# A change to a kernel

A Trainium2 kernel in raw Bass. Each change is traced through the code before it is run; then its result is given, and at the end why.

## The inputs

From the reference program:

~~~python
D_MODEL = 1024
BATCH = 1
SEQ = 512
DEPTH = 1
EPS = 1e-6
D_MIX = D_MODEL
GLA_HEADS = 4
GLA_DK = 64
GLA_DV = 128
GLA_WIDTH = GLA_HEADS * GLA_DV
GLA_QK_WIDTH = GLA_HEADS * GLA_DK
GLA_GATE_RANK = 16
GLA_GATE_NORMALIZER = 16.0
GLA_CHUNK = 64
SSD_HEADS = 8
SSD_HEAD_DIM = 64
SSD_WIDTH = SSD_HEADS * SSD_HEAD_DIM
SSD_GROUPS = 2
SSD_STATE = 64
SSD_CONV = 4
SSD_CHUNK = 128
SSD_BC_WIDTH = SSD_GROUPS * SSD_STATE
SSD_CONV_DIM = SSD_WIDTH + 2 * SSD_BC_WIDTH
IN_SIZES = (GLA_QK_WIDTH, GLA_QK_WIDTH, GLA_WIDTH, GLA_GATE_RANK, GLA_WIDTH,
            SSD_WIDTH, SSD_CONV_DIM, SSD_HEADS)
IN_TOTAL = (2 * GLA_QK_WIDTH + 2 * GLA_WIDTH + GLA_GATE_RANK
            + SSD_WIDTH + SSD_CONV_DIM + SSD_HEADS)
PEER_HEADS = 8
PEER_KEYS = 128
PEER_EXPERTS = PEER_KEYS * PEER_KEYS
PEER_TOPK = 16
PEER_DQ = 256
PEER_HALF = PEER_DQ // 2
PEER_BLOCK = 128
DEPTH_2 = 2
CHUNK = 64
N_A_LAYERS = DEPTH_2 // 2
N_B_LAYERS = DEPTH_2 - N_A_LAYERS
GMLP_BLOCK = 128
LN_EPS = 1e-5
def setup_inputs(seed=0):
    out = dict(first_inputs(seed))
    for name, value in second_inputs(seed + 1).items():
        if name != "x":
            out[name + "_2"] = value
    return out
def setup_inputs(seed=0):
    import zlib
    import numpy as np
    out = dict(_drawn_inputs(seed))
    spreads = {}
    factors = {'gla_norm_w': 3.313,
     'a_ln_b_2': 6.16,
     'ssd_conv_b': 3.333,
     'ssd_norm_w': 4.134,
     'norm_ffn_w': 3.382}
    for name, (base, spread) in spreads.items():
        noise = np.random.default_rng([zlib.crc32(name.encode()), seed]).standard_normal(out[name].shape)
        drawn = base * np.exp(spread * noise) if base else spread * noise
        out[name] = jnp.asarray(drawn.astype(out[name].dtype))
    for name, factor in factors.items():
        out[name] = (out[name] * factor).astype(out[name].dtype)
    return out
~~~

## The kernel

This version passes the check below. Parts that the changes do not touch are left out, as marked.

~~~python
import numpy as np
import concourse.bass as bass
from concourse import mybir
from contextlib import ExitStack
F32 = mybir.dt.float32
F32R = mybir.dt.float32r
I32 = mybir.dt.int32
U32 = mybir.dt.uint32
BF16 = mybir.dt.bfloat16
F16 = mybir.dt.float16
ALU = mybir.AluOpType
ACT = mybir.ActivationFunctionType
AX = mybir.AxisListType
T = 512
SP = 128
ND = T - SP
BW = 64
NB = ND // BW
NR = ND - 2 * BW
NL = 6
V_ORDER = list(range(128 - NL, 128)) + list(range(128 - NL))
EPS = 1e-6
LN_EPS = 1e-5
NEG = -3.0e38
GSCALE = 32768.0
COLS = {}
_n = 0
for _name, _k in (("mix", 8), ("ffn", 8), ("fin", 8), ("g2", 64), ("kv", 8), ("glab", 2), ("glan", 1),
                  ("cw", 24), ("cb", 6), ("dskip", 4), ("ssdn", 4), ("dtb", 1), ("alog", 1)):
    COLS[_name] = _n
    _n += _k
NVEC = _n
IN_A, IN_V, IN_Z, IN_G, W_OUT, W_Q, W_U, W_V = 0, 11, 15, 19, 23, 31, 47, 175
A_V, A_U, A_O, F0, W_K, W_V2, W_Q2, W_O2, F1, NT = 303, 311, 319, 327, 391, 399, 407, 415, 423, 487
LIN = (0, 1, 2, 3, 4)
XS = {"in": "DDDDDDDD", "out": "DDDDDDDD", "q": 16 * "D", "av": "DDDDDDDD", "ao": "DPPDPDPD", "up0": 16 * "D",
      "k": 16 * "D", "q2": "DDDDDDDD", "o2": "PPPPPPDD", "up1": 16 * "D"}
SUMS = (("in", 8), ("s0", 2), ("s1", 2), ("q", 8), ("fin", 8), ("av", 8),
        ("mo", 8), ("up0", 8), ("f0", 8), ("k", 8), ("o2", 8), ("up1", 8), ("f1", 8))
KEPT = ("in", "av", "up0", "k", "up1")
HALVED = ("q", "mo", "f0", "o2", "f1")
HALF = (slice(0, 256), slice(256, 512))
FIRST_SUMMED = ("q", "mo", "f0", "o2", "f1")
FIRST_ALL = ("q", "mo", "f0", "o2", "f1")
ALL_SUMMED = ("in", "s0", "s1", "fin", "av", "up0", "k", "up1")
class Counts:
    def __init__(self, i, n, sq, add, sb, rs, kept, spr, hf):
        self.i, self.n, self.sq, self.add, self.sb, self.rs, self.kept, self.spr = i, n, sq, add, sb, rs, kept, spr
        self.hf = hf
def sum_counts():
    out, i, sq, add, sb, rs, kept, spr, hf = {}, 0, 0, 0, 0, 0, 0, 0, 0
# ... lines 52 to 58 stand in the diff
def build_program(nc, A, out):
    ctx = ExitStack()
    def sb(name, shape, dt=F32, scope=None):
        return (scope or ctx).enter_context(nc.sbuf_tensor(name, shape, dt))
    def sem(name):
        return ctx.enter_context(nc.semaphore(name))
    N = sum_counts()
    gA = nc.dram_tensor("gA_scratch", (128, 128, ND), F32, kind="Internal").ap()
    acD = nc.dram_tensor("ac_scratch", (8, T), F32, kind="Internal").ap()
    gG = nc.dram_tensor("gG_scratch", (NB - 2, 128, 128, BW), F32, kind="Internal").ap()
    hT = sb("hT", [128, 8, T])
    operand = ExitStack()
    Xh = sb("Xh", [128, 8, T], F32R, scope=operand)
    Xl = sb("Xl", [128, 8, T], F32R, scope=operand)
    operand.close()
    rows_ = ExitStack()
    vgt = sb("vg", [128, 4, 1024], scope=rows_)
    vat = sb("va", [128, 8, 512], scope=rows_)
    rows_.close()
    under = sb("under", [128, 2, 8, T])
    wraw = sb("wraw", [128, 4, 1024])
    wh = sb("wh", [128, 4, 1024], F32R)
    wl = sb("wl", [128, 4, 1024], F32R)
    tmpb = sb("tmpb", [128, 4, T])
    sqb = sb("sqb", [128, 2, T])
    sqdg = sb("sqdg", [128, 2, T])
    sqacc, dg = sqdg[:, 0, :], sqdg[:, 1, :]
    rsb = sb("rsb", [128, 3, T])
    rst4 = sb("rst4", [128, 3, 4])
    fing = sb("fing", [128, 8])
    ident = sb("ident", [128, 128])
    ones = sb("ones", [128, 128])
    iota = sb("iota", [128, 128])
    vec = sb("vec", [128, NVEC])
    warmb = sb("warmb", [128, 1])
    epsc = sb("epsc", [128, 1])
    leps = sb("leps", [128, 1])
    ps = [ctx.enter_context(nc.psum_tensor(f"ps{i}", [128, T], F32)) for i in range(8)]
    RS, RS4 = rsb[:, 2, :], rst4[:, 2, :]
    mixer = ExitStack()
    xs = sb("xs", [128, 6, T], scope=mixer)
    zs = sb("zs", [128, 4, T], scope=mixer)
    acT_ = sb("acT", [8, T], scope=mixer)
    ea1 = sb("ea1", [8, 1], scope=mixer)
    tri = sb("tri", [128, 128], scope=mixer)
    gmask = sb("gmask", [128, 128], I32, scope=mixer)
    qT = sb("qT", [128, 2, T], scope=mixer)
    kT = sb("kT", [128, 2, T], scope=mixer)
    GE = sb("GE", [128, 4, T], scope=mixer)
    eGl = sb("eGl", [128, 2, 8], scope=mixer)
    kendt = sb("kendt", [128, 4, 256], scope=mixer)
    gss = sb("gss", [128, 4, 4], scope=mixer)
    Xd = sb("Xd", [128, 4, T], scope=mixer)
    Ss = sb("Ss", [128, 4, 256], scope=mixer)
    scm = sb("scm", [128, 2, T], scope=mixer)
    ead = sb("ead", [128, 4, 4], scope=mixer)
    dtt = sb("dtt", [128, 4, 8], scope=mixer)
    act_ = sb("actok", [128, 4, 8], scope=mixer)
    dte = sb("dte", [128, 4, 8], scope=mixer)
    vt = sb("vt", [128, 4, T], scope=mixer)
    Sg = sb("Sg", [128, 2, 8, 128], scope=mixer)
    gs = sb("gs", [128, 4, T], scope=mixer)
    Xw, Bt = vt[:, 0:3, :], vt[:, 3, 0:384].rearrange("p (c n) -> p c n", n=128)
    LT = Sg[:, :, :, :].rearrange("p a c v -> p (a c v)").rearrange("p (h t) -> p h t", t=T)
    ce = gs
    misc = kendt[:, 0:2, :].rearrange("p a t -> p (a t)")
    gsq = kendt[:, :, :].rearrange("p a t -> p (a t)").rearrange("p (b t) -> p b t", t=T)
    gmf = kendt[:, 3, 0:128]
    w2 = dg[:, 0:256]
    mixer.close()
# ... lines 129 to 183 left out
    fo = sb("fo", [128, 8, T], scope=ff)
# ... lines 185 to 212 left out
    s_half = sem("s_half")
# ... lines 214 to 251 left out
    freed = {}
    def bank_free(pe, b):
        if b in freed:
            pe.wait_ge(*freed[b])
# ... lines 256 to 269 left out
    B_AU, B_AO = lin_banks(8), lin_banks(10)
    B_FU = {0: lin_banks(5) + [6, 5] + lin_banks(25), 1: None}
    B_FD = {0: lin_banks(18), 1: None}
    B_K = lin_banks(5) + [6, 5] + lin_banks(1)
    B_Q2 = [3] + [7] * 7
    B_O2 = [7, 2, 3, 0, 1, 4, 3, 0, 1, 2]
    B_FU[1], B_FD[1] = lin_banks(5) + [6, 5] + lin_banks(25), lin_banks(18)
    B_TOK = [[6, 7, 0, 1], [2, 3, 4, 5]]
    B_V2 = [[b for b in range(4) if b != B_K[7]] + [b for b in range(4) if b == B_K[7]], [7, 4, 5, 6]]
    def pe_linear(pe, tile0, ms, banks, x, done, xh=None, xl=None, kcs=8, t0=0, each=None, first=(),
                  beside=None, late=None, soon=False):
        xh, xl = xh or Xh, xl or Xl
        per = kcs // 8
        i = 0
        while i < len(ms):
            group = list(first) if i == 0 and first else [ms[i]]
            for g in group:
                bank_free(pe, banks[g])
            halves = i == 0 and per == 1 and x is not None and len(x) == 16
            if halves:
                first_halves(pe, tile0, group, banks, x, beside, late, soon)
            for q in range(0 if halves else per):
                for g in group:
                    pe.wait_ge(s_wl, tile0 + per * g + q + 1)
                for k in range(8):
                    kc = 8 * q + k
                    if i == 0 and x is not None:
                        pe.wait_ge(*x[kc])
                    for g in group:
                        s = (tile0 + per * g + q) % 4
                        cs = slice(k * 128, k * 128 + 128)
                        mm = three(pe, ps[banks[g]][:, t0:T], wh[:, s, cs], wl[:, s, cs], xh[:, kc, t0:T],
                                   xl[:, kc, t0:T], kc == 0, kc == kcs - 1)
                        if k == 7:
                            mm.then_inc(s_wuse, 1)
                    if each is not None:
                        each(group[-1], kc)
            if halves and late is not None:
                group.append(late)
            for g in group:
                freed[banks[g]] = done(g)
            i += len(group)
    SOON = ({3: (0, 1, 2)}, {1: (5,), 3: (6,), 5: (7,)})
    def first_halves(pe, tile0, group, banks, x, beside, late, soon):
        def chunk(g, hf, kc):
            ts, w, cs = HALF[hf], (tile0 + g) % 4, slice(kc * 128, kc * 128 + 128)
            if hf == 0 and kc == 0:
                pe.wait_ge(s_wl, tile0 + g + 1)
            mm = three(pe, ps[banks[g]][:, ts], wh[:, w, cs], wl[:, w, cs], Xh[:, kc, ts], Xl[:, kc, ts], kc == 0, kc == 7)
            if hf and kc == 7:
                mm.then_inc(s_wuse, 1)
        for hf in range(2):
            if hf and late is not None:
                if not soon:
                    bank_free(pe, banks[late])
                for k in (3, 4) if soon else (0, 1):
                    chunk(late, 0, k)
            for kc in range(8):
                pe.wait_ge(*x[8 * hf + kc])
                for g in group:
                    chunk(g, hf, kc)
                if hf == 0 and beside and kc in beside:
                    beside[kc](pe)
                if soon:
                    if (hf, kc) == (0, 3):
                        bank_free(pe, banks[late])
                    for k in SOON[hf].get(kc, ()):
                        chunk(late, 0, k)
                elif hf and late is not None and kc < 6:
                    chunk(late, 0, kc + 2)
# ... lines 340 to 352 stand in the diff
                    if hf == 0 and kc % 8 == 0:
# ... lines 354 to 368 stand in the diff
            s = n % 4
            pe.wait_ge(s_wl, n + 1)
            for k in range(2):
                kc = 2 * q + k
                if half == 0:
                    pe.wait_ge(*x[kc])
                for tc in range(4):
                    ts = slice(tc * 128, tc * 128 + 128)
                    ws = slice(k * 512, k * 512 + 512)
                    if kc == 0:
                        bank_free(pe, banks[tc])
                    mm = three(pe, ps[banks[tc]][:, :], Xh[:, kc, ts], Xl[:, kc, ts], wh[:, s, ws], wl[:, s, ws],
                               kc == 0, kc == 7)
                    if (k, tc) == (1, 3):
                        mm.then_inc(s_wuse, 1)
                    if (kc, tc) in beside:
                        beside[kc, tc](pe)
            if q == 3:
                for tc in range(4):
                    freed[banks[tc]] = done(tc)
            if each is not None:
                each(q)
    def sum_square(act, name, c, src, hf=None):
        a, ts = N[name], slice(0, T) if hf is None else HALF[hf]
        if c == 0:
            act.wait_ge(s_sum, a.i)
            act.activation(sqacc[:, :], src, ACT.Square).then_inc(s_sq, 1)
        else:
            if c >= 3:
                act.wait_ge(s_add, a.add + c - 2)
            act.activation(sqb[:, (a.sb + c - 1) % 2, ts], src, ACT.Square).then_inc(s_sq, 1)
    def sum_add(dve, name, c):
        a = N[name]
        k = a.add + c - 1
        dve.wait_ge(s_sq, a.sq + c + 1)
        dve.wait_ge(s_add, k)
        dve.tensor_tensor(sqacc[:, :], sqacc[:, :], sqb[:, (a.sb + c - 1) % 2, :], ALU.add).then_inc(s_add, 1)
    def first_half_add(dve, name):
        a, ts = N[name], HALF[0]
        for c in (6, 7) if name in FIRST_ALL else (6,):
            dve.wait_ge(s_sq, a.sq + c + 1)
            dve.wait_ge(s_add, a.add + c - 1)
            dve.tensor_tensor(sqacc[:, ts], sqacc[:, ts], sqb[:, (a.sb + c - 1) % 2, ts], ALU.add).then_inc(s_add, 1)
    def blocks_of(hf):
        return range(4) if hf is None else range(2 * hf, 2 * hf + 2)
    def root_pe(pe, name, b, hf=None, at=None):
        a, k = N[name], hf or 0
        if at is None or 0 in at:
            bank_free(pe, b)
        parts = [sqacc, sqb[:, (a.sb + a.n - 2) % 2, :]]
        if name in ALL_SUMMED or (hf == 0 and name in FIRST_ALL):
            parts = parts[:1]
            pe.wait_ge(s_add, a.add + a.n - 1)
        elif hf is None:
            pe.wait_ge(s_add, a.add + a.n - 2)
            pe.wait_ge(s_sq, a.sq + a.n)
        else:
            summed = hf == 0 and name in FIRST_SUMMED
            if not summed:
                parts.append(sqb[:, (a.sb + a.n - 3) % 2, :])
            pe.wait_ge(s_add, a.add + a.n - 3 + summed)
            pe.wait_ge(s_sq, a.sq + a.n + 2 * hf)
        for c in blocks_of(hf) if at is None else at:
            cs = slice(c * 128, c * 128 + 128)
            for p, part in enumerate(parts):
                mm = pe.matmul(ps[b][:, c:c + 1], part[:, cs], ones[:, 0:1], start=p == 0, stop=p == len(parts) - 1)
        if at is None or 3 in at:
            mm.then_inc(s_sum, 1)
            freed[b] = (s_root, a.i + k + 1)
    def root_beside(pe, name, b):
        return lambda m, kc: root_pe(pe, name, b, at=(2 * kc - 8, 2 * kc - 7)) if kc in (4, 5) else None
    def root_act(act, name, b, scale, hf=None):
        a, cs = N[name], slice(blocks_of(hf)[0], blocks_of(hf)[-1] + 1)
        act.wait_ge(s_sum, a.i + (hf or 0) + 1)
        act.activation(rst4[:, a.rs, cs], ps[b][:, cs], ACT.Sqrt, bias=epsc[:, 0:1], scale=scale).then_inc(s_root, 1)
    def root_dve(dve, name, hf=None):
        a, cs = N[name], slice(blocks_of(hf)[0], blocks_of(hf)[-1] + 1)
        dve.wait_ge(s_root, a.i + (hf or 0) + 1)
        dve.reciprocal(rst4[:, a.rs, cs], rst4[:, a.rs, cs]).then_inc(s_rec, 1)
    def spread_pe(pe, name, b, read, hf=None):
        a = N[name]
# ... lines 450 to 454 left out
        freed[b] = read
    def spread_keep_dve(dve, name, b):
        a = N[name]
# ... lines 458 to 477 left out
    def fold_hi(act, name, c, w, i0, hf=None):
        ts = slice(0, T) if hf is None else HALF[hf]
        act.activation(Xh[:, c, ts], hT[:, c, ts], ACT.Identity, scale=weight(w, i0 + c)).then_inc(s_xh, 1)
    def fold_lo(dve, name, c, w, i0, hf=None):
        ts, e = slice(0, T) if hf is None else HALF[hf], c + 8 * (hf or 0)
# ... lines 483 to 587 left out
    def turn_dt_pe(pe):
# ... lines 589 to 597 left out
        freed[b] = (s_sd, 2)
    def last_sums_pe(pe):
# ... lines 600 to 604 left out
        freed[b] = (s_sx, 2)
    def turn_b_pe(pe):
# ... lines 607 to 612 left out
        freed[b] = (s_sx, 4)
    def turn_x_pe(pe, tc):
# ... lines 615 to 620 left out
        freed[b] = (s_xd, 2 * tc + 1)
    def ssd_scores_pe(pe):
# ... lines 623 to 625 left out
        for c in range(4):
            cs = slice(c * 128, c * 128 + 128)
            for g in range(2):
                p = slice(64 * g, 64 * g + 64)
                mm = pe.matmul(ps[b[g]][:, cs], xs[p, 4, cs], xs[p, 5, cs], start=True, stop=True)
        mm.then_inc(s_xp, 1)
        for g in range(2):
            freed[b[g]] = (s_scm, g + 1)
    def ssd_states_pe(pe):
        pe.wait_ge(s_sx, 4)
        for c in range(3):
# ... lines 637 to 643 left out
            freed[b] = (s_ss2, 2 * c + 1)
    def ssd_pair_pe(pe, m):
        b, p = AUX[f"y{m}"], slice(64 * (m // 2), 64 * (m // 2) + 64)
# ... lines 647 to 652 left out
        for c in range(4):
            cs = slice(c * 128, c * 128 + 128)
            for i in range(2):
                h, op = 2 * m + i, slice(64 * i, 64 * i + 64)
                mm = pe.matmul(ps[b][op, cs], Xd[:, c, h * 64:(h + 1) * 64], LT[:, h % 4, cs], start=True, stop=(c == 0))
            for i in range(2):
                j, op = (2 * m + i) % 4, slice(64 * i, 64 * i + 64)
# ... lines 660 to 662 left out
        freed[b] = (s_yz, m + 1)
    def gla_turn_pe(pe):
        pe.wait_ge(s_gd, 6)
        for k in range(2):
            b = AUX[f"kt{k}"]
            bank_free(pe, b)
            for i in range(2):
                ts = slice((2 * k + i) * 128, (2 * k + i) * 128 + 128)
# ... lines 671 to 673 left out
            freed[b] = (s_kt, k + 1)
    def gla_scores_pe(pe):
        for m in range(2):
# ... lines 677 to 679 left out
            for tc in range(4):
                ts = slice(tc * 128, tc * 128 + 128)
                for i in range(2):
                    p = slice(64 * i, 64 * i + 64)
                    mm = pe.matmul(ps[b[i]][:, ts], kT[p, m, ts], qT[p, m, ts], start=True, stop=True)
            mm.then_inc(s_kp, 1)
            for i in range(2):
                freed[b[i]] = (s_ac, 2 * m + i + 1)
    def gla_states_pe(pe, tc):
# ... lines 689 to 693 left out
        for m in range(2):
            for q in range(2):
                for i in range(len(b)):
                    r = slice(64 * i, 64 * i + 64)
# ... lines 698 to 701 left out
        for i in range(len(b)):
            freed[b[i]] = (s_st, 2 * (2 * tc + i) + 2)
    def gla_use_pe(pe, tc):
        b = (AUX[f"u{tc}0"], AUX[f"u{tc}1"])
        ts = slice(tc * 128, tc * 128 + 128)
# ... lines 707 to 711 left out
        for m in range(2):
            ms = slice(m * 128, m * 128 + 128)
# ... lines 714 to 716 left out
            for i in range(2):
                c = 2 * tc + i
                for q in range(2):
                    p = slice(64 * q, 64 * q + 64)
# ... lines 721 to 723 left out
        for q in range(2):
            freed[b[q]] = (s_gr, 4 * tc + 3 + q)
    def gla_back_pe(pe, tc):
# ... lines 727 to 732 left out
        freed[b] = XL["out"][tc]
    def in_pe(pe):
# ... lines 735 to 737 left out
        def done(g):
            return (s_in, g + 1)
        def project(g):
            pe_linear(pe, IN_A, [g], B_INA, None, done)
        def project_z(m, each=None):
            pe_linear(pe, IN_Z, [m], B_TOK4, None, lambda g: (s_in, 12 + g), each=each)
        def within_v(q):
# ... lines 745 to 747 left out
            elif q == 1:
                ssd_scores_pe(pe)
            elif q == 2:
# ... lines 751 to 761 left out
        for c, gs in ((0, (0, 1)), (1, (0, 1)), (0, (2,)), (1, (2,)), *((c, (0, 1, 2)) for c in range(2, 8))):
            pe.wait_ge(*XL["in"][c])
            for g in gs:
                pe.wait_ge(s_wl, IN_A + g + 1)
                cs = slice(c * 128, c * 128 + 128)
                mm = three(pe, ps[B_INA[g]][:, :], wh[:, g, cs], wl[:, g, cs], Xh[:, c, :], Xl[:, c, :], c == 0, c == 7)
                if c == 7:
                    mm.then_inc(s_wuse, 1)
                    freed[B_INA[g]] = done(g)
# ... lines 771 to 777 left out
        for m in range(2):
# ... lines 779 to 782 left out
            freed[b] = (s_ga, 2 * m + 1)
# ... lines 784 to 814 left out
    def lt_act(act, h):
# ... lines 816 to 818 left out
        for c in range(4):
            cs = slice(c * 128, c * 128 + 128)
# ... lines 821 to 841 left out
    def in_act(act):
# ... lines 843 to 890 left out
        for g in range(2):
            p = slice(64 * g, 64 * g + 64)
# ... lines 893 to 979 left out
    def gate_sums_dve(dve, m):
# ... lines 981 to 984 left out
        for c in range(8):
            cs = slice(c * 64, c * 64 + 64)
# ... lines 987 to 1038 left out
    def ssd_norm_dve(dve, g):
        name = f"s{g}"
        a = N[name]
# ... lines 1042 to 1060 left out
    def in_dve(dve):
# ... lines 1062 to 1101 left out
        for c in range(4):
            cs = slice(c * 128, c * 128 + 128)
# ... lines 1104 to 1201 left out
        for tc in range(4):
            ts = slice(tc * 128, tc * 128 + 128)
            dve.wait_ge(s_xh, XH["out"][tc])
            dve.scalar_tensor_tensor(out=Xl[:, 0:4, ts], in0=ps[FT[tc]][:, :].rearrange("p (h t) -> p h t", h=4),
                                     scalar=col("glan"), in1=Xh[:, 0:4, ts].bitcast(F32), op0=ALU.mult,
                                     op1=ALU.subtract).then_inc(XL["out"][tc][0], 1)
    s_ho = sem("s_ho")
    def out_pe(pe):
        def part(g, n, kc):
            if n == 0:
                pe.wait_ge(s_wl, W_OUT + g + 1)
                bank_free(pe, B_OUT[g])
            s, cs = (W_OUT + g) % 4, slice(kc * 128, kc * 128 + 128)
            mm = three(pe, ps[B_OUT[g]][:, :], wh[:, s, cs], wl[:, s, cs], Xh[:, kc, :], Xl[:, kc, :], n == 0, n == 7)
            if n == 7:
                mm.then_inc(s_wuse, 1)
                freed[B_OUT[g]] = (s_ho, g + 1)
        chunks = (4, 5, 6, 7, 0, 1, 2, 3)
        for n in range(4):
            pe.wait_ge(*XL["out"][chunks[n]])
            part(0, n, chunks[n])
        for n in range(4):
            for g in (1, 2):
                part(g, n, chunks[n])
            if n == 2:
                gla_back_pe(pe, 0)
                gla_back_pe(pe, 1)
        gla_back_pe(pe, 2)
        gla_back_pe(pe, 3)
        for n in range(4):
            part(3, n, chunks[n])
        pe.wait_ge(*XL["out"][3])
        for n in range(4, 8):
            for g in range(3):
                part(g, n, chunks[n])
        for n in range(4, 8):
            part(3, n, chunks[n])
        pe_linear(pe, W_OUT, [4, 5], B_OUT, None, lambda g: (s_ho, g + 1))
        last_halves(pe, "q", W_OUT, B_OUT, lambda g: (s_ho, g + 1), q_read)
    def q_read(hf):
        return s_xt, XTK["q", 8 * hf + 7] + 1
    def second_root(name, read, root=1, spread=5):
        return {root: lambda pe: root_pe(pe, name, 5, 1), spread: lambda pe: spread_pe(pe, name, 7, read(1), 1)}
    def out_act(act):
        for n in range(4, 7):
            split_hi(act, W_OUT + n)
        for m in range(6):
            if m >= 3:
                split_hi(act, W_OUT + m + 4)
            act.wait_ge(s_ho, m + 1)
            sum_square(act, "q", m, hT[:, m, :])
        warm_sqrt(act)
        out_square_act(act, 0, 6)
        out_square_act(act, 0, 7)
        root_act(act, "q", 5, 1.0 / 1024, 0)
        split_hi(act, W_Q + 2)
        out_square_act(act, 1, 6)
    def out_square_act(act, hf, m):
        act.wait_ge(s_ho, 2 * hf + m + 1)
        sum_square(act, "q", m, hT[:, m, HALF[hf]], hf)
    def out_dve(dve):
        for m in range(6):
            dve.wait_ge(s_wuse, W_OUT + m + 1)
            dve.tensor_tensor(hT[:, m, :], hT[:, m, :], ps[B_OUT[m]][:, :], ALU.add).then_inc(s_ho, 1)
            if m >= 2:
                sum_add(dve, "q", m - 1)
        out_half_dve(dve, 0, 6)
        sum_add(dve, "q", 5)
        out_half_dve(dve, 0, 7)
        first_half_add(dve, "q")
# ... lines 1272 to 1278 stand in the diff
    def out_half_dve(dve, hf, m):
        ts = HALF[hf]
        half_done(dve, "q", hf, m, W_OUT + m + 1)
        dve.tensor_tensor(hT[:, m, ts], hT[:, m, ts], ps[B_OUT[2 * hf + m]][:, ts], ALU.add).then_inc(s_ho, 1)
    def out_pool(pool):
        for m in range(6):
            split_lo(pool, W_OUT + m + 4)
    s_kb = sem("s_kb")
    s_qe, s_qs, s_ss = sem("s_qe"), sem("s_qs"), sem("s_ss")
    s_top = sem("s_top")
    def top_count(m, tc, k):
        return 5 * (4 * m + tc) + k
    def query_sp(sp):
        for n in range(W_OUT + 4, W_OUT + 16):
            load_w(sp, n)
        sp.wait_ge(*XL["out"][3])
        sp.dma_start(kb[:, :, :], A["keysT"].rearrange("m p k -> p m k")).then_inc(s_kb, 16)
        for n in range(W_Q + 8, W_Q + 24):
            load_w(sp, n)
    def query_x_dve(dve):
        a = N["q"]
        for hf in range(2):
            ts = HALF[hf]
            dve.wait_ge(s_spr, a.spr + hf + 1)
            for c in range(8):
                x_tmp_free(dve, "q", 8 * hf + c)
                dve.scalar_tensor_tensor(out=x_tmp("q", 8 * hf + c)[:, ts], in0=hT[:, c, ts], scalar=col("ffn", c),
                                         in1=ps[6 + hf][:, ts], op0=ALU.mult, op1=ALU.mult).then_inc(s_xt, 1)
                if c:
                    query_lo(dve, hf, c - 1)
                if c == 7:
                    query_lo(dve, hf, 7)
                if hf == 0 and c == 1:
                    split_lo(dve, W_Q + 2)
                if hf == 0 and c == 3:
                    out_half_dve(dve, 1, 7)
            if hf == 0:
                root_dve(dve, "q", 1)
                split_lo(dve, W_Q + 3)
    def query_lo(e, hf, c):
        ts, n = HALF[hf], 8 * hf + c
        e.wait_ge(s_xh, XH["q"][n])
        e.tensor_tensor(Xl[:, c, ts], x_tmp("q", n)[:, ts], Xh[:, c, ts].bitcast(F32),
                        ALU.subtract).then_inc(XL["q"][n][0], 1)
    def query_x_act(act):
        act.wait_ge(s_half, N["q"].hf + 2)
        for hf in range(2):
            ts = HALF[hf]
            if hf:
                act.wait_ge(s_wuse, W_Q)
            for c in range(8):
                n = 8 * hf + c
                act.wait_ge(s_xt, XTK["q", n] + 1)
                act.activation(Xh[:, c, ts], x_tmp("q", n)[:, ts], ACT.Copy).then_inc(s_xh, 1)
                if n == 3:
                    out_square_act(act, 1, 7)
                if n == 5:
                    split_hi(act, W_Q + 3)
                if n == 7:
                    root_act(act, "q", 5, 1.0 / 1024, 1)
    def score_bank(m):
        return 5 + m % 3
    def score_pe(pe, m):
        b = score_bank(m)
        pe.wait_ge(s_qe, m + 1)
        if m == 0:
            pe.wait_ge(s_kb, 16)
        bank_free(pe, b)
        for tc in range(4):
            ts = slice(tc * 128, tc * 128 + 128)
            mm = pe.matmul(ps[b][:, ts], qb[:, m % 2, ts], kb[:, m, :], start=True, stop=True)
        mm.then_inc(s_qs, 1)
        freed[b] = (s_ss, m + 1)
# ... lines 1352 to 1424 left out
    def second_dve(dve, tc, part):
# ... lines 1426 to 1483 left out
        elif part == 9:
            equal(1)
            times(1)
        elif part == 10:
            total(0)
            total(1)
        elif part == 11:
# ... lines 1491 to 1510 left out
    def gate_pe(pe, i):
# ... lines 1512 to 1521 left out
        freed[b] = (s_gb, i // 4 + 1)
    def up_pe(pe):
# ... lines 1524 to 1529 left out
        for m in range(128):
            pe_linear(pe, W_U, [m], B_U, None, lambda g: (s_gl, g + 1), t0=SP, each=each)
            if m in TURN:
# ... lines 1533 to 1539 left out
                freed[b] = (s_it, 3 * tc)
            if m == ROWTURN:
                x3 = fetch[0].rearrange("p (c t) -> p c t", t=128)
                pe.wait_ge(s_rsum, 128 // SP)
                for half in range(2):
# ... lines 1545 to 1549 left out
                    freed[b] = (s_rx, half + 1)
# ... lines 1551 to 1562 left out
    def up_act(act):
        for m in range(128):
# ... lines 1565 to 1580 left out
            if m in TURN:
                tc = TURN[m]
                act.wait_ge(s_itp, tc)
                ts = slice(tc * 128 - SP, tc * 128 + 128 - SP)
# ... lines 1585 to 1641 left out
    def gate_parts_dve(dve, tc):
        ts = slice(tc * 128 - SP, tc * 128 + 128 - SP)
# ... lines 1644 to 1685 left out
    def up_sp(sp):
        for m in range(128):
# ... lines 1688 to 1696 left out
            if m == 15:
                for s in range(128 // SP):
                    rows, cs = slice(SP * s, SP * s + SP), slice(SP * s, SP * s + SP)
# ... lines 1700 to 1703 left out
            if m in STORE:
# ... lines 1705 to 1707 left out
                for piece in (2 * i, 2 * i + 1):
                    bs = slice(8 * piece, 8 * piece + 8)
# ... lines 1710 to 1746 left out
    def down_three(pe, half, tc, m, start, stop):
        w, ts, cs = (W_V + m) % 4, slice(tc * 128, tc * 128 + 128), slice(half * 512, half * 512 + 512)
        return three(pe, ps[down_bank(half, tc)][:, :], Hh[:, m % 3, ts], Hl[:, m % 3, ts], wh[:, w, cs], wl[:, w, cs], start,
                     stop)
    def down_last_pe(pe, half, tc):
# ... lines 1752 to 1757 left out
        freed[down_bank(half, tc)] = (s_tok, 3 * half + tc + 1)
# ... lines 1759 to 1768 left out
    def down_fold_pe(pe, half):
# ... lines 1770 to 1772 left out
        for dc in range(4 * half, 4 * half + 4):
# ... lines 1774 to 1777 left out
            freed[b] = (s_hp, dc + 1)
# ... lines 1779 to 1909 left out
    def fin_dve(dve):
        a = N["fin"]
# ... lines 1912 to 1921 left out
    def both_roots_dve(dve):
        a = N["av"]
# ... lines 1924 to 1926 left out
        dve.tensor_tensor(rst4[:, a.rs, :], rst4[:, a.rs, :], rst4[:, N["fin"].rs, :], ALU.mult).then_inc(s_rec, 1)
# ... lines 1928 to 1955 left out
    def gating_pe(pe, g):
# ... lines 1957 to 1965 left out
        freed[b] = (s_gt, 2 * g + 1)
    def gmlp_pe(pe):
# ... lines 1968 to 1970 left out
        for m in range(8):
            pe_linear(pe, A_U, [m], B_AU, None, lambda g: (s_ue, g + 1))
            if m == 0:
                spread_pe(pe, "av", 5, (s_kept, N["av"].kept + 1))
# ... lines 1975 to 1978 left out
    def gmlp_act(act):
# ... lines 1980 to 1982 left out
        a = N["av"]
# ... lines 1984 to 2028 left out
    def last_act(act, name, tile0, banks, dst, s, hf, m):
        ts, b = HALF[hf], banks[2 * hf + m]
# ... lines 2031 to 2033 left out
    def gmlp_dve(dve):
# ... lines 2035 to 2054 left out
        dve.wait_ge(s_kept, N["av"].kept + 1)
# ... lines 2056 to 2086 left out
    HG = {"mo": 0, "f0": 32, "o2": 64, "f1": 96}
    def hg_read(name):
        return lambda hf: (s_hg, HG[name] + 16 * hf + 15)
    def add_norm_dve(dve, name, src, i0, nxt=None, w=None, w0=0, beside={}, copied=None, early=(), halves=2):
        a = N[name]
        for hf in range(halves):
            ts, n0 = HALF[hf], HG[name] + 16 * hf
# ... lines 2094 to 2112 left out
    def fold_norm_act(act, name, w, i0, used, beside, tile0):
        before = {"up0": "mo", "k": "f0", "up1": "o2"}[name]
        if before == "f0":
            act.wait_ge(s_wuse, used)
        else:
            act.wait_ge(s_half, N[before].hf + 2)
        for hf in range(2):
# ... lines 2120 to 2131 left out
    s_fo = {l: sem(f"s_fo{l}") for l in range(2)}
    s_xg = sem("s_xg")
    TURNED_H, TURNED_X, COPIED_A, COPIED_D = (41, 42, 45, 47), (43, 44, 46, 48), 24, 16
    def last_tile(n):
        return slice(256 + 128 * (n // 2), 384 + 128 * (n // 2))
    def h_bank(bd, n):
        return ([b for b in LIN if b not in bd[6:10]][0], bd[6], bd[7], 7)[n]
    def x_bank(bd, n):
        return (bd[8], 6, bd[9], h_bank(bd, 0))[n]
    def h_turn_pe(pe, bd, n):
        b = h_bank(bd, n)
# ... lines 2143 to 2147 left out
        freed[b] = (s_pa, COPIED_A + n) if n else (s_pd, COPIED_D + 1)
    def x_turn_pe(pe, bd, n):
        b = x_bank(bd, n)
        bank_free(pe, b)
        pe.wait_ge(s_xg, 4 * (n % 2) + 4)
        for c in range(4):
            mm = pe.transpose(ps[b][:, c * 128:(c + 1) * 128], fo[:, 4 * (n % 2) + c, last_tile(n)], ident[:, :])
        mm.then_inc(s_tp, 1)
    def tail_pe(pe, bd):
        a = N["f1"]
# ... lines 2158 to 2160 left out
        h_turn_pe(pe, bd, 0)
        h_turn_pe(pe, bd, 1)
# ... lines 2163 to 2165 left out
        pe.wait_ge(s_sq, a.sq + a.n + 2)
# ... lines 2167 to 2170 left out
        x_turn_pe(pe, bd, 0)
        x_turn_pe(pe, bd, 1)
        h_turn_pe(pe, bd, 2)
        x_turn_pe(pe, bd, 2)
        h_turn_pe(pe, bd, 3)
        x_turn_pe(pe, bd, 3)
    def x_scale_act(act, c):
        act.activation(fo[:, c, HALF[1]], fo[:, c, HALF[1]], ACT.Identity, scale=col("g2", 56 + c)).then_inc(s_xg, 1)
    def h_copy_act(act, bd, n):
        act.wait_ge(s_tp, TURNED_H[n])
        act.activation(tmpb[:, n, :], ps[h_bank(bd, n)][:, :], ACT.Copy).then_inc(s_pa, 1)
    def second_add_dve(dve):
        a, ts = N["f1"], HALF[1]
        dve.wait_ge(s_sq, a.sq + 9)
        dve.wait_ge(s_add, a.add + 7)
        dve.tensor_tensor(sqacc[:, ts], sqacc[:, ts], sqb[:, (a.sb + 5) % 2, ts], ALU.add).then_inc(s_add, 1)
    def tail_dve(dve, bd):
        a = N["f1"]
        dve.wait_ge(s_tp, TURNED_H[0])
        dve.tensor_copy(tmpb[:, 0, :], ps[h_bank(bd, 0)][:, :]).then_inc(s_pd, 1)
# ... lines 2191 to 2193 left out
        for n in range(4):
# ... lines 2195 to 2197 left out
            dve.scalar_tensor_tensor(out=tmpb[:, n, :], in0=ps[x_bank(bd, n)][:, :],
# ... lines 2199 to 2210 left out
    def ffn_pe(pe, layer):
        up, sq_ = "up0" if layer == 0 else "up1", "f0" if layer == 0 else "f1"
        for half in range(2):
            t0 = ffn_tile(layer, half, False, 0)
            bu = B_FU[layer][16 * half:16 * half + 16]
            bd = B_FD[layer][8 * half:8 * half + 8 + 2 * half]
            done = lambda g, half=half: (s_fe[layer], 16 * half + g + 1)
            if half == 0:
                pe_linear(pe, t0, [0, 1, 2, 3], bu, XL[up], done, first=(0, 1, 2),
                          beside=second_root(*(("mo", hg_read("mo")) if layer == 0 else ("o2", hg_read("o2")))), late=3, soon=True)
                pe_linear(pe, t0, [4], bu, None, done)
                pe_linear(pe, t0, [5], bu, None, done, each=root_beside(pe, up, 5))
                spread_pe(pe, up, 7, (s_kept, N[up].kept + 1))
                pe_linear(pe, t0, list(range(6, 16)), bu, None, done)
            else:
                pe_linear(pe, t0, list(range(16)), bu, None, done)
            x = [(s_fl[layer], 16 * half + c + 1) for c in range(16)]
            down = lambda g, half=half: (s_fo[layer], 8 * half + g + 1)
            pe_linear(pe, t0 + 16, list(range(8 - 2 * half)), bd, x, down, xh=Fh, xl=Fl, kcs=16)
        last_halves(pe, sq_, t0 + 16, bd, down, hg_read(sq_), xh=Fh, xl=Fl, kcs=16)
        if layer:
            tail_pe(pe, bd)
    def ffn_act(act, layer):
        up, sq_ = "up0" if layer == 0 else "up1", "f0" if layer == 0 else "f1"
        for half in range(2):
            t0 = ffn_tile(layer, half, False, 0)
            bu = B_FU[layer][16 * half:16 * half + 16]
            bd = B_FD[layer][8 * half:8 * half + 8 + 2 * half]
# ... lines 2239 to 2249 left out
                act.activation(tmpb[:, k % 4, :], tmpb[:, k % 4, :], ACT.Square).then_inc(s_fr[layer], 1)
            for m in range(8 - 2 * half):
                for q in range(2):
                    split_hi(act, t0 + 16 + 2 * m + q + 4)
                if half == 0:
                    act.wait_ge(s_wuse, t0 + 16 + 2 * m + 2)
                    act.activation(fo[:, m, :], ps[bd[m]][:, :], ACT.Copy).then_inc(s_fo[layer], 1)
                else:
                    act.wait_ge(s_fo[layer], 8 + m + 1)
                    sum_square(act, sq_, m, fo[:, m, :])
        warm_sqrt(act)
        def square(hf, m):
            act.wait_ge(s_fo[layer], 8 + 2 * hf + m + 1)
            sum_square(act, sq_, m, fo[:, m, HALF[hf]], hf)
        root = lambda hf: root_act(act, sq_, 5, 1.0 / 1024, hf)
        square(0, 6)
        square(0, 7)
        root(0)
        if layer == 0:
            split_hi(act, W_K)
            def second_6():
                square(1, 6)
                split_hi(act, W_K + 2)
            def second_7():
                square(1, 7)
                split_hi(act, W_K + 3)
            fold_norm_act(act, "k", "kv", 0, t0 + 16, {0: lambda: split_hi(act, W_K + 1), 2: second_6, 4: second_7,
                                                       7: lambda: root(1)}, W_K)
        else:
            for c in range(6):
                x_scale_act(act, c)
            square(1, 6)
            x_scale_act(act, 6)
            square(1, 7)
            x_scale_act(act, 7)
            root(1)
            h_copy_act(act, bd, 1)
            h_copy_act(act, bd, 2)
            h_copy_act(act, bd, 3)
    def ffn_dve(dve, layer):
        up, sq_ = "up0" if layer == 0 else "up1", "f0" if layer == 0 else "f1"
        root_dve(dve, up)
        spread_keep_dve(dve, up, 7)
        dve.wait_ge(s_kept, N[up].kept + 1)
        for half in range(2):
            t0 = ffn_tile(layer, half, False, 0)
            bu = B_FU[layer][16 * half:16 * half + 16]
            bd = B_FD[layer][8 * half:8 * half + 8 + 2 * half]
            def low(m):
                k = 16 * half + m
                dve.wait_ge(s_fr[layer], 2 * k + 2)
                dve.tensor_tensor(Fl[:, m, :], tmpb[:, k % 4, :], Fh[:, m, :].bitcast(F32),
                                  ALU.subtract).then_inc(s_fl[layer], 1)
            for m in range(16):
                k = 16 * half + m
                dve.wait_ge(s_wuse, t0 + m + 1)
                if k >= 4:
                    dve.wait_ge(s_fl[layer], k - 3)
                dve.scalar_tensor_tensor(out=tmpb[:, k % 4, :], in0=ps[bu[m]][:, :], scalar=0.0, in1=RS, op0=ALU.max,
                                         op1=ALU.mult).then_inc(s_fe[layer], 1)
                if m:
                    low(m - 1)
            low(15)
            if half:
                for m in range(6):
                    dve.wait_ge(s_wuse, t0 + 16 + 2 * m + 2)
                    dve.wait_ge(s_fo[layer], m + 1)
                    dve.tensor_tensor(fo[:, m, :], fo[:, m, :], ps[bd[m]][:, :], ALU.add).then_inc(s_fo[layer], 1)
                    if m >= 2:
                        sum_add(dve, sq_, m - 1)
        def last(hf, m):
# ... lines 2321 to 2327 stand in the diff
        first_half_add(dve, sq_)
        root_dve(dve, sq_, 0)
        if layer == 0:
            def second_6():
                last(1, 6)
                split_lo(dve, W_K + 1)
            def second_root_k():
                root_dve(dve, sq_, 1)
                split_lo(dve, W_K + 3)
            add_norm_dve(dve, sq_, fo, 24, "k", "kv", 0,
                         {0: lambda: split_lo(dve, W_K), 2: second_6, 3: lambda: split_lo(dve, W_K + 2),
                          4: lambda: last(1, 7), 7: second_root_k})
            for c in range(1, 8):
                sum_add(dve, "k", c)
        else:
            add_norm_dve(dve, sq_, fo, 56, beside={0: lambda: last(1, 6), 2: lambda: second_add_dve(dve),
                                                   6: lambda: last(1, 7)}, halves=1)
            tail_dve(dve, bd)
    s_ke, s_ve, s_qq = sem("s_ke"), sem("s_ve"), sem("s_qq")
    s_bd, s_bm = [sem("s_bd0"), sem("s_bd1")], sem("s_bm")
    s_asp, s_scr, s_neg, s_ex, s_wt = (sem(n) for n in ("s_sc", "s_scr", "s_neg", "s_ex", "s_wt"))
    s_tp, s_pa, s_pd = sem("s_tp"), sem("s_pa"), sem("s_pd")
    s_ov, s_at, s_oe = sem("s_ov"), sem("s_at"), sem("s_oe")
    OFF = (0, 128, 384, 768)
    JOF = (0, 512, 1024, 896)
    S_A, S_B, S_O = (0, 1), (2, 3), 6
    READ = ((0, 3, 0, 0), (1, 3, 1, 0), (0, 2, 2, 0), (0, 0, 2, 384), (0, 1, 0, 0), (1, 2, 3, 0), (1, 0, 3, 384),
            (1, 1, 1, 0))
    READ_0 = ((0, 3, 0, 0), (0, 2, 2, 0), (0, 0, 2, 384), (0, 1, 0, 0), (1, 3, 1, 0), (1, 2, 3, 0), (1, 0, 3, 384),
              (1, 1, 1, 0))
    def bias_of(p):
        return tmpb[:, 2 * (p % 2):2 * (p % 2) + 2, :]
    def bias_sp(sp, p):
        if p == 0:
            sp.wait_ge(s_fl[0], 32)
        if p >= 2:
            sp.wait_ge(s_scr, 8 * (p - 1))
        sp.dma_start(bias_of(p), A["relb"][2 * p:2 * p + 2, :, :].rearrange("h p t -> p h t")).then_inc(s_bd[p % 2], 16)
    def att_sp(sp):
        for n in range(W_K + 8, W_V2 + 8):
            load_w(sp, n)
        bias_sp(sp, 0)
        bias_sp(sp, 1)
        for n in range(W_V2 + 8, W_V2 + 16):
            load_w(sp, n)
        for m in range(8):
            load_w(sp, W_Q2 + m + 8)
            if 1 <= m <= 6:
                bias_sp(sp, m + 1)
        for n in range(W_O2 + 8, W_O2 + 16):
            load_w(sp, n)
    def bias_pool(pool, p):
        pool.wait_ge(s_bd[p % 2], 16 * (p // 2 + 1))
        pool.memset(bias_of(p)[0:64, :, 448:512], -1e30).then_inc(s_bm, 1)
        pool.wait_ge(s_bm, p + 1)
    def att_pool(pool):
        for n in range(W_K + 4, W_V2 + 11):
            split_lo(pool, n)
        bias_pool(pool, 0)
        bias_pool(pool, 1)
        pool.wait_ge(s_qq, 2)
        split_lo(pool, W_V2 + 11)
        pool.wait_ge(s_wt, 10)
        for m in range(8):
            split_lo(pool, W_Q2 + m + 4)
            pool.wait_ge(s_wl, W_Q2 + m + 5)
            if 1 <= m <= 6:
                bias_pool(pool, m + 1)
        for c in range(6):
            x_lo(pool, "o2", c, qTs[:, c, :])
        for n in range(W_O2 + 4, W_O2 + 10):
# ... lines 2399 to 2401 left out
    def att_scores_pe(pe, p, part):
# ... lines 2403 to 2406 left out
        banks = S_B if part == 1 else last_banks(p) if part == 2 else S_A
        for b in banks:
            bank_free(pe, b)
        for I, o in (((3, 0),), ((2, 0), (0, 384)), ((1, 0),))[part]:
            n = 128 * (I + 1)
            for i in range(2):
                r = 64 * i
                mm = pe.matmul(ps[banks[i]][:, o:o + n], qTs[r:r + 64, p, I * 128:(I + 1) * 128], kTs[r:r + 64, p, 0:n],
                               start=True, stop=True)
        mm.then_inc(s_asp, 1)
        for i in range(2):
            read = ((1, 2), (4, 7), (5, 8)) if p else ((1, 5), (3, 7), (4, 8))
            freed[banks[i]] = (s_scr, 8 * p + read[part][i])
# ... lines 2420 to 2455 left out
    def att_turn_pe(pe, p):
        for k, (i, blocks) in enumerate(ATT_TURN):
# ... lines 2458 to 2467 left out
            freed[b] = (s_pd, 2 * p + k // 2 + 1) if k % 2 else (s_pa, 3 * p + k // 2 + 1)
# ... lines 2469 to 2487 left out
    def att_values_pe(pe, p, Js=(0, 1, 2, 3)):
# ... lines 2489 to 2502 left out
        freed[S_O] = (s_at, p + 1) if p < 6 else XL["o2"][p]
# ... lines 2504 to 2509 left out
    def o2_part_pe(pe, gs, kcs):
        for kc in kcs:
            pe.wait_ge(*XL["o2"][kc])
            for g in gs:
# ... lines 2514 to 2516 left out
                s, cs = (W_O2 + g) % 4, slice(kc * 128, kc * 128 + 128)
                mm = three(pe, ps[B_O2[g]][:, :], wh[:, s, cs], wl[:, s, cs], Xh[:, kc, :], Xl[:, kc, :], kc == 0, kc == 7)
                if kc == 7:
                    mm.then_inc(s_wuse, 1)
                    freed[B_O2[g]] = (s_oe, g + 1)
    def att_pe(pe):
        pe_linear(pe, W_K, [0, 1, 2, 3], B_K, XL["k"], lambda g: (s_ke, g + 1), first=(0, 1, 2),
                  beside=second_root("f0", hg_read("f0")), late=3)
        pe_linear(pe, W_K, [4], B_K, None, lambda g: (s_ke, g + 1))
        pe_linear(pe, W_K, [5], B_K, None, lambda g: (s_ke, g + 1), each=root_beside(pe, "k", 5))
        spread_pe(pe, "k", 7, (s_kept, N["k"].kept + 1))
# ... lines 2528 to 2550 left out
    def att_act(act):
        a = N["k"]
# ... lines 2553 to 2608 left out
    def att_dve(dve):
        root_dve(dve, "k")
        spread_keep_dve(dve, "k", 7)
        dve.wait_ge(s_kept, N["k"].kept + 1)
# ... lines 2613 to 2623 left out
        for ts in (HALF[1], HALF[0]):
# ... lines 2625 to 2646 left out
    def sync_program(sp):
# ... lines 2648 to 2655 left out
        for c in range(8):
            sp.wait_ge(s_hg, HG["f1"] + 2 * c + 2)
            sp.dma_start(ov[:, c, :], hT[:, c, HALF[0]]).then_inc(s_out, 16)
# ... lines 2659 to 2784 left out
~~~

## The check

Each version is built for the chip and then run in the instruction-level simulator with its race detector on. The run must end, and the outputs must be finite and agree with the reference within bounds. A version can fail by a data race, a semaphore race, a deadlock, NaN or inf, wrong values, a read of memory that it has not written, or a refusal by the build. The simulator fills memory that was never written with NaN and refuses most reads of bytes that still belong to an earlier tile.

## Change 1, to the kernel above

~~~diff
--- before.py
+++ after.py
@@ -52,7 +52,7 @@
     for name, n in SUMS:
         two = name in HALVED
         out[name] = Counts(i, n, sq, add, sb, 2 if name in KEPT else rs % 2, kept, spr, hf)
-        i, sq, add, sb, hf = i + 1 + two, sq + n + 2 * two, add + max(0, n - 2 - two + (name in FIRST_SUMMED + ALL_SUMMED) + (name in FIRST_ALL)), sb + n - 1, hf + 2 * two
+        i, sq, add, sb, hf = i + 1 + two, sq + n + 2 * two, add + max(0, n - 2 - two + (name in FIRST_SUMMED + ALL_SUMMED) + (name in FIRST_ALL)), sb + n - 1, hf + 2 * two - (name == "f0")
         spr += 1 + two
         rs, kept = rs + (name not in KEPT), kept + (name in KEPT)
     return out
@@ -340,13 +340,17 @@
         if late is not None:
             for kc in range(8):
                 chunk(late, 1, kc)
+    def half_bank(name, hf, m):
+        return 6 if (name, m) == ("f0", 6) else 2 * hf + m
     def last_halves(pe, name, tile0, banks, done, read, root=5, spread=(6, 7), xh=None, xl=None, kcs=8):
         xh, xl = xh or Xh, xl or Xl
         per = kcs // 8
+        whole = half_bank(name, 1, 6) == 6
         for hf in range(2):
-            ts = HALF[hf]
-            for m in (6, 7):
-                b = banks[2 * hf + m]
+            for m in (7,) if whole and hf else (6, 7):
+                both = whole and m == 6
+                ts = slice(0, T) if both else HALF[hf]
+                b = banks[half_bank(name, hf, m)]
                 bank_free(pe, b)
                 for kc in range(kcs):
                     n, cs = tile0 + per * m + kc // 8, slice(kc % 8 * 128, kc % 8 * 128 + 128)
@@ -354,15 +358,19 @@
                         pe.wait_ge(s_wl, n + 1)
                     mm = three(pe, ps[b][:, ts], wh[:, n % 4, cs], wl[:, n % 4, cs], xh[:, kc, ts], xl[:, kc, ts], kc == 0,
                                kc == kcs - 1)
-                    if hf and kc % 8 == 7:
+                    if (hf or both) and kc % 8 == 7:
                         mm.then_inc(s_wuse, 1)
-                    if hf and m == 6 and kc == per + 1 + (name in FIRST_ALL):
+                    if hf and m == (7 if whole else 6) and kc == per + 1 + (name in FIRST_ALL):
                         root_pe(pe, name, root, 0)
-                    if hf and m == 6 and kc == per + 5:
+                    if hf and m == (7 if whole else 6) and kc == per + 5:
                         spread_pe(pe, name, spread[0], read(0), 0)
-                if hf == 0:
+                if both:
+                    freed[b] = done(8)
+                elif hf == 0:
                     mm.then_inc(s_half, 1)
-                freed[b] = done(2 * hf + m)
+                    freed[b] = done(7)
+                else:
+                    freed[b] = done(2 + m)
     def pe_linear_tok(pe, tile0, half, banks, x, done, each=None, beside={}):
         for q in range(4):
             n = tile0 + 4 * half + q
@@ -1272,7 +1280,9 @@
         root_dve(dve, "q", 0)
         out_half_dve(dve, 1, 6)
     def half_done(e, name, hf, m, tiles):
-        if hf == 0:
+        if hf == 0 and name == "f0" and m == 7:
+            e.wait_ge(s_half, N[name].hf + 1)
+        elif hf == 0 and name != "f0":
             e.wait_ge(s_half, N[name].hf + m - 5)
         else:
             e.wait_ge(s_wuse, tiles)
@@ -2321,7 +2331,7 @@
             ts = HALF[hf]
             half_done(dve, sq_, hf, m, t0 + 16 + 2 * m + 2)
             dve.wait_ge(s_fo[layer], m + 1)
-            dve.tensor_tensor(fo[:, m, ts], fo[:, m, ts], ps[bd[2 * hf + m]][:, ts], ALU.add).then_inc(s_fo[layer], 1)
+            dve.tensor_tensor(fo[:, m, ts], fo[:, m, ts], ps[bd[half_bank(sq_, hf, m)]][:, ts], ALU.add).then_inc(s_fo[layer], 1)
         last(0, 6)
         sum_add(dve, sq_, 5)
         last(0, 7)
~~~

### Trace

1. The diff, hunk by hunk.
- `sum_counts`: `hf` after "f0" advances by 1 instead of 2. Touches the `s_half` targets of f0's successors.
- `last_halves`: new `half_bank`, an index into `banks`. For "f0", tile row 6 is done once over all 512 columns into `banks[6]`, and hf 1 holds m=7 only. Moves `s_wuse` incs, `root_pe`, `spread_pe`, `s_half` and `freed`.
- `half_done`: f0's hf 0 m=7 waits `s_half` at hf+1. f0's m=6 falls to `s_wuse`.
- `ffn_dve.last`: PSUM operand index through `half_bank`.

2. Which names take the new path? `whole = half_bank(name, 1, 6) == 6`. For "q", "mo", "o2" and "f1" this is 2+6=8, so False. For "f0" it is 6, so True. With whole False, the loop, `ts`, the index and the root and spread places reduce to the old ones. One thing differs: hf 0, m=6 now records `done(7)` instead of `done(6)`. That question is taken in step 8.

3. `s_half` counts. `SUMS` order gives q.hf=0, mo.hf=2, f0.hf=4. PE adds 2 in q and 2 in mo. In f0, m=6 takes the `if both` branch with no increment, and m=7 hf 0 takes `elif hf == 0: mm.then_inc(s_half, 1)`, giving 5. DVE waits `N["f0"].hf + 1` = 5. Then o2.hf=5 and waits 5+6-5=6 and 7. PE gives 6 and 7. `fold_norm_act` for up1 waits 5+2=7. f1.hf=7 waits 8 and 9, which are the last two increments. For k, `before == "f0"` waits on `s_wuse`, not on the removed second increment. PE alone increments this semaphore in the printed code, and no count is left short.

4. `s_wuse` counts in f0, half 1. F0=327 and W_K=391, so t0+32=391 and t0=359. m=6 uses tiles 16+12 and 16+13 beyond t0, which are 387 and 388, with `kc % 8 == 7` at kc 7 and 15: `s_wuse` reaches 388, then 389 = t0+30. m=7 hf 0 adds nothing. m=7 hf 1 brings 390 and 391. DVE's `last(0, 6)` passes tiles = t0+16+12+2 = 389, met by the stop matmul of m=6. The increment is attached to the matmul, and matmuls complete in order by the Trainium skill's TensorE page, so all 512 columns are in place. `last(1, 6)` waits for the same 389. `last(1, 7)` waits for 391.

5. Weight slots. Tiles 387 and 388 sit in slots 3 and 0 and are read only in the m=6 pass, so releasing them earlier loses nothing. Tiles 389 and 390 are read in both passes of m=7 and counted only in hf 1. `s_wl` waits stand under `if hf == 0 and kc % 8 == 0`, which both rows still go through. ACT's split loop reaches t0+16+11+4 = t0+31, covering tile 390. W_K=391 takes slot 3, whose last user was 387. Does some wait for 389 rely on m=7 hf 0 being over? The printed ones are `last(0,6)` and `last(1,6)`; both read only m=6's bank. The bodies of `split_hi` and `load_w` are left out.

6. Banks and `s_fo[0]`. Half 0 brings it to 8, DVE's m=0..5 to 14, `last(0,6)` 15, `last(0,7)` 16, `last(1,6)` 17, `last(1,7)` 18. `down` with half=1 gives 8+g+1: `done(8)`=17 is the second reader of `bd[6]`, `done(7)`=16 the reader of `bd[7]`, and `done(9)`=18 that of `bd[9]`. Index 6 is into `bd`, so it is a bank of `LIN`, not physical bank 6 where `spread_pe` writes. `h_bank` treats `bd[6:10]` as banks of LIN leaving one over; `lin_banks` itself is left out. While DVE reads `bd[6]`, PE writes `bd[7]` and then `bd[9]`, separate banks. So the collision that the PSUM page warns of needs PE back in `bd[6]`, and the next taker must first see 17. `bd[8]` keeps its older `freed` entry; with a cycle of five that is row 3's, value 12, whose reader ran long before.

7. Could waiting for 17 close a cycle? With five-bank cycling, `B_K[1]` is the bank of `bd[6]`, so PE's first group in `att_pe` may now block until `last(1,6)`. DVE reaches it in `add_norm_dve` beside 2. Before that it needs: `last(0,6)` (389), `last(0,7)` (`s_half` 5), ACT squares (`s_fo` 15 and 16), root_pe, root_act, `root_dve`, spread. For whole, root_pe is at m=7 hf 1, kc = 2+1+1 = 4 and spread at kc = 7, both inside `last_halves`, before any K bank is requested. `split_lo(dve, W_K)` needs tile 387's slot, already free, and ACT's `split_hi(act, W_K)`, placed right after `root(0)`. ACT's beside 0 splits W_K+1 (slot of 388, free). So 17 comes without `att_pe`. ACT's `second_6` then wants slot 389's count of 390, given by the end of `last_halves`, likewise ahead of PE's stall. No cycle appears, only delay. Lines 2094 to 2112 and 2120 to 2131 are left out, but the old root at beside 1 of `att_pe` already required DVE to reach beside 4 with at most kc 1 of K done.

8. The `done(7)` change for the other names. The bank of row 6 hf 0 is withheld until the (0,7) reader too. That reader needs only the second `s_half` increment, made before hf 1 starts. It would cycle only if `banks[7]` equalled `banks[6]`: `B_O2[6:10]` is 3,0,1,2 and the LIN lists cycle. In f1, `h_turn_pe(1)` takes `bd[6]`; `last(0,7)` precedes anything that waits for it. In q, `out_half_dve(0,7)` comes before `root_dve`. The later target is stronger, so it cannot admit a race.

9. Sum-of-squares buffers. DVE and ACT orders are unchanged: squares (0,6), (0,7), later (1,6), (1,7). `root_pe` hf 0 waits `s_add >= a.add + 7`, satisfied by `first_half_add`, whose squares come from `fo` at counts 15 and 16. It reads `sqacc` columns 0 to 255 only. The hf 1 root is still in `second_root` at kc 1 with `s_sq` a.n+2. Nothing there shifted.

10. Operands. The m=6 matmul is 512 fp32 columns, exactly one bank, starting at kc 0 and stopping at kc 15, with `Fh` and `Fl` full width as in rows 0 to 5. The start flag clears `bd[6]` alone, and no other group is open there. DVE's `ps[bd[half_bank(...)]][:, ts]` reads index 6 for both halves and 7 or 9 for m=7, matching the writer. `half_bank` is defined in the enclosing function before both users run.

11. Weighing. No fault was met. The riskiest access is DVE's read of `bd[6]` columns 256 to 511 in `last(1, 6)`, long after PE has moved on. It is closed before by `s_wuse` 389 and after by `freed[b] = done(8)`, value 17. What is left over are unseen lines: a literal `s_half` use, or an odd `lin_banks`. The forecast is that the version passes.

Verdict before the run: it passes the check (chance of passing: 90 in 100).

### Result

The version passed the check. It also gave the right result on a Trainium2 chip.

## Why change 1 passed

A near version deadlocked:

~~~text
DeadlockException: Deadlock detected!
simulate(): machine quiescent with 31 timeline(s) still parked — deadlock:
  core 0 I-11610: parked on SemWait { wait: SyncWait { sync_type: semaphore, id: 124, ant_name: Some("s_half"), wait_mode: sem_ge_imm, wait_value: Some(6), wait_reg: None }, receive_overhead_ns: 11 }
  core 0 I-1707: parked on SemWait { wait: SyncWait { sync_type: semaphore, id: 111, ant_name: Some("s_wl"), wait_mode: sem_ge_imm, wait_value: Some(392), wait_reg: None }, receive_overhead_ns: 0 }
[cut]
~~~

From that version to this one:

~~~diff
--- before.py
+++ after.py
@@ -53,5 +53,5 @@
         two = name in HALVED
         out[name] = Counts(i, n, sq, add, sb, 2 if name in KEPT else rs % 2, kept, spr, hf)
-        i, sq, add, sb, hf = i + 1 + two, sq + n + 2 * two, add + max(0, n - 2 - two + (name in FIRST_SUMMED + ALL_SUMMED) + (name in FIRST_ALL)), sb + n - 1, hf + 2 * two
+        i, sq, add, sb, hf = i + 1 + two, sq + n + 2 * two, add + max(0, n - 2 - two + (name in FIRST_SUMMED + ALL_SUMMED) + (name in FIRST_ALL)), sb + n - 1, hf + 2 * two - (name == "f0")
         spr += 1 + two
         rs, kept = rs + (name not in KEPT), kept + (name in KEPT)
@@ -1281,5 +1281,7 @@
         out_half_dve(dve, 1, 6)
     def half_done(e, name, hf, m, tiles):
-        if hf == 0:
+        if hf == 0 and name == "f0" and m == 7:
+            e.wait_ge(s_half, N[name].hf + 1)
+        elif hf == 0 and name != "f0":
             e.wait_ge(s_half, N[name].hf + m - 5)
         else:
~~~

The weak place is the count on `s_half`. In f0, row 6 is now one full-width pass whose `if both:` branch only records `freed[b] = done(8)`, so PE increments `s_half` once there, after row 7 of the first half. q and mo bring it to 4, so f0 ends at 5.

The near version kept `e.wait_ge(s_half, N[name].hf + m - 5)`. For f0, hf is 4, so row 7 waits for 6, as the message prints. The sixth increment would have to come from o2, which depends on f0's result. I-11610 is therefore likely DVE's wait in `last(0, 7)`. `split_lo(dve, W_K)` comes later on DVE, and tile W_K is 391, so the parked `s_wl` wait for 392 fits.

Here row 7 waits for `N[name].hf + 1` = 5. Row 6 waits on `s_wuse` 389, which the last matmul of its pass brings.

`- (name == "f0")` keeps later targets in step: o2 starts at 5 and waits for 6 and 7, up1's fold for 7, f1 for 8 and 9, and PE reaches 9. Without that term, o2's row 7 would wait for 8 when PE has given 7 (not run). The rule comes from the code: each wait target must be a total that PE can reach before it needs the waiter.

The trace in hindsight. Step 3 decided it: it recounted `s_half` through q, mo, f0, o2 and f1 and gave 5, then 6 and 7, then 8 and 9, all of which recount correctly. Step 4's 389 and 391 and step 6's 15 to 18 also hold. Step 6 and the start of step 7 lean on `lin_banks`, whose body is left out, and step 5 leaves `split_hi` and `load_w` unseen. Step 7 also passes over the left-out lines of `add_norm_dve` and the fold. The pass settles the doubts about a literal `s_half` use, an odd bank list and a cycle through value 17; the chip's right result agrees.

To carry over. When a change merges two half passes and so drops an increment of a running semaphore, recount both the waits inside that phase and the base offset of every later phase against the producer's total at that point.
